# A change to a kernel

A Trainium2 kernel in Tile for eight cores. Each change is traced through the code before it is run; then its result is given, and at the end why.

## The inputs

From the reference program:

~~~python
D_MODEL = 1024
BATCH = 1
SEQ = 512
DEPTH = 1
CHUNK = 64
Q_BLOCK = 128
EPS = 1e-6
D_MIX = D_MODEL
SB_WIDTH = D_MIX // 2
SB_HEADS = 8
SB_HEAD_DIM = SB_WIDTH // SB_HEADS
GLA_WIDTH = D_MIX - SB_WIDTH
GLA_HEADS = 4
GLA_DV = GLA_WIDTH // GLA_HEADS
GLA_DK = GLA_DV // 2
GLA_KEY_WIDTH = GLA_HEADS * GLA_DK
GLA_GATE_RANK = 16
GLA_GATE_TAU = 16.0
IN_SIZES = (SB_WIDTH, SB_WIDTH, SB_WIDTH,
            GLA_KEY_WIDTH, GLA_KEY_WIDTH, GLA_WIDTH,
            GLA_GATE_RANK,
            GLA_WIDTH)
D_IN_PROJ = SB_WIDTH * 3 + GLA_KEY_WIDTH * 2 + GLA_WIDTH + GLA_GATE_RANK + GLA_WIDTH
PEER_HEADS = 8
PEER_N_KEYS = 128
PEER_N_EXPERTS = PEER_N_KEYS * PEER_N_KEYS
PEER_QUERY_DIM = 256
PEER_HALF = PEER_QUERY_DIM // 2
PEER_TOPK = 16
PEER_TOKEN_BLOCK = 128
kernel_name = "hybrid_sb_gla_peer_adaln_block"
_drawn_inputs = setup_float32
def setup_float32(seed: int = 0) -> dict:
    key = jax.random.key(0)
    ks = jax.random.split(key, 16)
    d = D_MODEL
    nrm = jax.random.normal
    return {
        "x": nrm(ks[0], (BATCH, SEQ, d), jnp.float32),
        "c": nrm(ks[1], (BATCH, d), jnp.float32),
        "w_ada": nrm(ks[2], (DEPTH, d, 6 * d), jnp.float32) * (0.5 * d ** -0.5),
        "b_ada": nrm(ks[3], (DEPTH, 6 * d), jnp.float32) * 0.05,
        "w_in": nrm(ks[4], (DEPTH, d, D_IN_PROJ), jnp.float32) * d ** -0.5,
        "w_gla_gate_up": nrm(ks[5], (DEPTH, GLA_GATE_RANK, GLA_KEY_WIDTH), jnp.float32) * GLA_GATE_RANK ** -0.5,
        "b_gla_gate": nrm(ks[6], (DEPTH, GLA_KEY_WIDTH), jnp.float32) * 0.1,
        "g_sb_norm": 1.0 + 0.02 * nrm(ks[7], (DEPTH, SB_WIDTH), jnp.float32),
        "g_gla_norm": 1.0 + 0.02 * nrm(ks[8], (DEPTH, GLA_WIDTH), jnp.float32),
        "w_out": nrm(ks[9], (DEPTH, D_MIX, d), jnp.float32) * D_MIX ** -0.5,
        "w_peer_q": nrm(ks[10], (DEPTH, d, PEER_HEADS * PEER_QUERY_DIM), jnp.float32) * d ** -0.5,
        "peer_keys_a": nrm(ks[11], (DEPTH, PEER_HEADS, PEER_N_KEYS, PEER_HALF), jnp.float32) * PEER_HALF ** -0.5,
        "peer_keys_b": nrm(ks[12], (DEPTH, PEER_HEADS, PEER_N_KEYS, PEER_HALF), jnp.float32) * PEER_HALF ** -0.5,
        "peer_u": nrm(ks[13], (DEPTH, PEER_N_EXPERTS, d), jnp.float32) * d ** -0.5,
        "peer_v": nrm(ks[14], (DEPTH, PEER_N_EXPERTS, d), jnp.float32) * PEER_HEADS ** -0.5,
        "g_final": 1.0 + 0.02 * nrm(ks[15], (d,), jnp.float32),
    }
def setup_float32(seed=0):
    import zlib
    import numpy as np
    out = dict(_drawn_inputs(seed))
    spreads = {}
    factors = {'b_gla_gate': 6.65,
     'g_sb_norm': 125.22,
     'g_gla_norm': 196.848,
     'g_final': 23.561,
     'w_peer_q': 8.0,
     'peer_keys_a': 8.0,
     'peer_keys_b': 8.0,
     'peer_u': 8.0,
     'peer_v': 8.0}
    for name, (base, spread) in spreads.items():
        noise = np.random.default_rng([zlib.crc32(name.encode()), seed]).standard_normal(out[name].shape)
        drawn = base * np.exp(spread * noise) if base else spread * noise
        out[name] = __import__('jax').numpy.asarray(drawn.astype(out[name].dtype))
    for name, factor in factors.items():
        out[name] = (out[name] * factor).astype(out[name].dtype)
    return out
def setup_inputs():
    return {k: jnp.asarray(v).astype(jnp.bfloat16) for k, v in setup_float32(0).items()}
~~~

## The kernel

This version passes the check below. Parts that the changes do not touch are left out, as marked.

~~~python
import math
import concourse.bass as bass
from concourse import mybir
from concourse.kernels.custom_comms.mesh import (
    tile_mesh_allgather_device,
    tile_mesh_alltoall_device,
)
AF = mybir.ActivationFunctionType
OP = mybir.AluOpType
AX = mybir.AxisListType
BF = mybir.dt.bfloat16
F16 = mybir.dt.float16
F32 = mybir.dt.float32
I32 = mybir.dt.int32
G = [list(range(8))]
# ... lines 16 to 18 left out
T = 512
D = 1024
GROUPS = [(0, 1, 16), (1, 1, 8), (2, 2, 5), (4, 4, 3), (8, 8, 1)]
NCAND = 54
DUMP = None
def input_shard_spec():
    return {
# ... lines 26 to 28 left out
        "b_gla_gate": (None, PAIR),
        "g_sb_norm": (None, ALL),
        "g_gla_norm": (None, ALL),
        "w_peer_q": (None, None, ALL),
        "peer_keys_a": (None, ALL, None, None),
        "peer_keys_b": (None, ALL, None, None),
# ... lines 35 to 43 stand in the diff
    def after(inst, ref):
        tc.add_manual_dep(inst.ins, ref.ins.name,
# ... lines 46 to 51 stand in the diff
            return psp.tile([128, n], dt, tag=tag, name="b" + tag, bufs={"z": 2, "g": 1, "t": 1, "pa": 2, "pb": 2}[tag])
        S.preload_act_table_set("natural_log_exp_and_others")
        identf = keep.tile([128, 128], F32, name="identf")
        ident16 = keep.tile([128, 128], F16, name="ident16")
        identb = keep.tile([128, 128], BF, name="identb")
        onesb = keep.tile([128, 128], BF, name="onesb")
        epst = keep.tile([128, 1], F32, name="epst")
        iota_i = keep.tile([128, 128], I32, name="iota_i")
        UT = keep.tile([128, 8, 2048], BF, name="UT")
        wout = keep.tile([128, 8, D], BF, name="wout", tag="wo")
        wq = keep.tile([128, 8, 256], BF, name="wq")
        keysT = keep.tile([128, 2, 128], F16, name="keysT")
        h2own = keep.tile([128, 2, 8, 32], F16, name="h2own")
        x1T = keep.tile([128, 2, 8, 32], F32, name="x1T")
        H2 = [keep.tile([128, 8, 8, 32], F16, name=f"H2{i}") for i in range(2)]
        modf = keep.tile([128, 48], F32, name="modf")
        PV = keep.tile([128, 64], F32, name="PV")
        SO = keep.tile([128, 2, 8, 32], F16, name="SO")
        RO = keep.tile([128, 2, 8, 32], F16, name="RO")
        P.memset(identf[:], 1.0)
        P.affine_select(out=identf[:], in_=identf[:], pattern=[[1, 128]], compare_op=OP.is_equal,
                        fill=0.0, base=0, channel_multiplier=-1)
        for idn in (identb, ident16):
            P.memset(idn[:], 1.0)
            P.affine_select(out=idn[:], in_=idn[:], pattern=[[1, 128]], compare_op=OP.is_equal,
# ... lines 77 to 80 left out
        def rsq(out, ssq, n, tmp):
            np_ = out.shape[0]
            S.activation(tmp, ssq, AF.Ln, bias=epst[0:np_], scale=1.0 / n)
            return S.activation(out, tmp, AF.Exp, scale=-0.5)
        def ut_block(j, us):
            for kk in range(2):
                b = bank("z", BF)
                for k4 in range(4):
                    for a2 in range(2):
                        k = kk * 4 + k4
                        PE.transpose(b[:, k4 * 256 + a2 * 128:k4 * 256 + (a2 + 1) * 128],
                                     us[j][:, a2, k * 128:(k + 1) * 128], identb[:])
                dst = UT[:, kk * 4:kk * 4 + 4, j * 256:(j + 1) * 256]
                src = b[:].rearrange("p (k e) -> p k e", k=4)
                if kk == 0:
                    S.copy(dst, src)
                else:
                    V.tensor_copy(dst, src)
        with tc.sbuf_pool(name="ph1", bufs=1) as p1:
# ... lines 100 to 107 left out
            wada2 = keep.tile([128, 4 * D], BF, name="wada2", tag="a1")
            xown = p1.tile([64, D], BF, name="xown")
            WS = p1.tile([128, 8, 320], BF, name="WS")
# ... lines 111 to 117 left out
            def prefetch(dst, src, depth=2, hold=None):
                d = nc.sync.dma_start(out=dst, in_=src)
                if hold is not None:
                    tc.add_manual_dep(d.ins, hold.ins.name,
                                      mybir.DependencyInfo(mybir.DependencyClass.Sync,
                                                           mybir.DependencyReason.DATA),
                                      reason="keep the queue free")
                if len(chain) >= depth:
                    tc.add_manual_dep(d.ins, chain[-depth].ins.name,
                                      mybir.DependencyInfo(mybir.DependencyClass.Sync,
                                                           mybir.DependencyReason.DATA),
                                      reason="prefetch depth")
                chain.append(d)
# ... lines 131 to 182 left out
            trin = p1.tile([128, 128], F16, name="trin")
            nones = p1.tile([128, 128], F16, name="nones")
            negm = p1.tile([128, 128], F16, name="negm")
            m01 = p1.tile([128, 128], mybir.dt.int16, name="m01")
# ... lines 187 to 201 left out
            cT = p1.tile([128, 1], F16, name="cT")
# ... lines 203 to 210 left out
            mall2 = p1.tile([128, 8, 32], F32, name="mall2")
# ... lines 212 to 219 left out
            hT = [p1.tile([128, 8, 256], F16, name=f"hT{i}") for i in range(2)]
# ... lines 221 to 232 left out
            def xpose(i):
# ... lines 234 to 238 left out
                seq.append(t_)
            xpose(0)
            wlT = p0.tile([16, D], BF, name="wlT")
            b = bank("pa", BF)
            for k in range(8):
                t_ = after(PE.transpose(b[0:16, k * 128:(k + 1) * 128], wlr[:, k], identb[:]), seq[-1])
            seq.append(t_)
            S.copy(wlT[:], b[0:16, :])
            xpose(1)
            tp = bank("t", BF)
            t_ = after(PE.transpose(tp[:, 0:64], PR[:], identb[0:64, 0:64]), seq[-1])
            seq.append(t_)
            S.copy(PV[:], tp[:, 0:64])
            xpose(2)
            b = bank("pa")
            for k in range(8):
                t_ = after(PE.matmul(b[:, k * 64:(k + 1) * 64], wlT[:, k * 128:(k + 1) * 128], wup[:],
                                     start=True, stop=True), seq[-1])
            seq.append(t_)
            S.activation(WZG[:, :, 0:64], b[:].rearrange("p (k c) -> p k c", k=8), AF.Copy, scale=-1.0)
            P.tensor_copy(WZG[:, :, 64:128], wgr[:])
            xpose(3)
            sc1 = p0.tile([128, 8], F32, name="sc1")
            sc2 = keep.tile([128, 8], F32, name="sc2")
# ... lines 263 to 275 stand in the diff
            az = pa.tile([64, T], F32, name="az")
            mz = pa.tile([64, T], F32, name="mz")
            bc = pa.tile([64, 4, 128], F32, name="bc")
            qT = pa.tile([64, T], F16, name="qT")
            kT = pa.tile([64, T], F16, name="kT")
            mq = pa.tile([64, 4], F32, name="mq")
            mk = pa.tile([64, 4], F32, name="mk")
            qg = pa.tile([64, 4, 128], F32, name="qg")
            kg = pa.tile([64, 4, 128], F32, name="kg")
            qb = pa.tile([64, 4, 128], BF, name="qb")
            kb = pa.tile([64, 4, 128], BF, name="kb")
            fe = pa.tile([64, 3], F32, name="fe")
            vs = pa.tile([128, 4, 64], F16, name="vs")
            vg = pa.tile([128, 4, 128], F16, name="vg")
            gr = pa.tile([64, T], F32, name="gr")
            ngr = pa.tile([64, T], F32, name="ngr")
            sq = pa.tile([64, T], BF, name="sq")
            lr_ = pa.tile([64, T], F32, name="lr_")
            kn = pa.tile([128, 3, 64], BF, name="kn")
            sc = pa.tile([128, 4, 128], F16, name="sc")
            kvs = pa.tile([64, 3, 128], F32, name="kvs")
# ... lines 297 to 304 left out
            bzg = bank("g")
            def flat(t, hf):
                return t[:, 2 * hf:2 * hf + 2].rearrange("p c t -> p (c t)")
            def proj(out, wt, hf, bias=None):
                for k in range(8):
                    m = PE.matmul(out, wt[:, k], hT[hf][:, k], start=(k == 0), stop=(k == 7 and bias is None))
# ... lines 311 to 333 stand in the diff
                proj(bp[:, 0:256], WS[:, :, 0:128], hf)
# ... lines 335 to 347 stand in the diff
                    PE.matmul(zz, kT[:, i * 128:(i + 1) * 128], qT[:, hf * 256 + q0:hf * 256 + 256],
                              start=(i % 2 == 0), stop=False, skip_group_check=True)
# ... lines 350 to 438 stand in the diff
                    cc_ = 2 * hf + c
# ... lines 440 to 451 stand in the diff
                pt = "pa" if hf == 0 else "pb"
                bm = [bank(pt) for _ in range(2)]
                for db in range(8):
                    b = bm[db % 2][:, (db // 2) * 32:(db // 2 + 1) * 32]
                    for r in range(8):
                        PE.matmul(b, wout[:, r, db * 128:(db + 1) * 128], RO[:, hf, r], start=(r == 0), stop=(r == 7))
                    V.scalar_tensor_tensor(x1T[:, hf, db], b, modf[:, 16 + db:17 + db], xoT[:, db, hf * 32:hf * 32 + 32],
                                           OP.mult, OP.add)
                S.activation(sq2[:, hf], x1T[:, hf], AF.Square)
                P.tensor_tensor(x1s[:, hf], x1T[:, hf], bcast(sc2[:]), OP.mult)
                b2 = bank(pt)
                for k in range(8):
                    PE.matmul(b2[:, 0:32], onesb[:], sq2[:, hf, k], start=(k == 0), stop=(k == 7))
                rsq(r2[:, hf], b2[:, 0:32], D, r2[:, hf])
# ... lines 466 to 597 stand in the diff
            NT = 16
            iota2 = p2.tile([128, 128, 16], F16, name="iota2")
            P.tensor_copy(iota2[:], iota_i[:].unsqueeze(2).to_broadcast([128, 128, 16]))
            def onehots(ch):
                A = p2.tile([128, 128, NT], F16, name="A", tag="A", bufs=2)
                B = p2.tile([128, 128, NT], F16, name="B", tag="B", bufs=2)
                def cb(x_):
                    o = (ch % 2) * NT
                    return AGB[ch // 2][:, x_, o:o + NT].unsqueeze(1).to_broadcast([128, 128, NT])
                V.tensor_tensor(A[:], iota2[:], cb(0), OP.is_equal)
                V.tensor_tensor(B[:], iota2[:], cb(1), OP.is_equal)
                V.tensor_tensor(A[:], A[:], cb(2), OP.mult)
                return A, B
            def gates(ch, fill):
                A, B = onehots(ch)
                for t4 in range(NT // 4):
                    b = bank("z")
                    for q in range(4):
                        t = t4 * 4 + q
                        PE.matmul(b[:, q * 128:(q + 1) * 128], B[:, :, t], A[:, :, t], start=True, stop=True)
                    S.copy(Gs[:, ch].rearrange("p s a t -> p t (s a)")[:, t4 * 4:t4 * 4 + 4],
                           b[:].rearrange("p (t e) -> p t e", t=4))
                    for _ in range(4):
                        next(fill, None)
                for _ in fill:
                    pass
                tile_mesh_alltoall_device(tc, Gr[:, ch].rearrange("p r a t -> p r (a t)"),
                                          Gs[:, ch].rearrange("p s a t -> p s (a t)"), replica_groups=G)
# ... lines 626 to 631 stand in the diff
                av = act[0][:, a4:a4 + 4]
                gl.append(after(S.activation(av, av, AF.Gelu), gl[0]))
            gates(0, u_steps(1, 1))
            gates(1, u_steps(1, 2))
            u_pair(1, 3)
            gates(2, u_steps(1, 4))
            gates(3, u_steps(1, 5))
            u_pair(1, 6)
            u_pair(1, 7)
            for ch in range(4):
                for a4 in range(0, 16, 4):
                    weigh(ch, a4)
# ... lines 644 to 649 stand in the diff
            sq3 = p2.tile([128, 2, 8, 32], BF, name="sq3")
            yo = p2.tile([128, 2, 8, 32], F32, name="yo")
            xg = p2.tile([128, 2, 8, 32], BF, name="xg")
            fs = p2.tile([32, 2, 4, 256], BF, name="fs")
            r3 = p2.tile([32, 2], F32, name="r3")
            r3a = [p2.tile([32, 8, 1], F32, name=f"r3a{i}") for i in range(2)]
            FO = [keep.tile([32, 8, 4, 256], BF, name="FO0", tag="wo"), p2.tile([32, 8, 4, 256], BF, name="FO1")]
            bss = bank("g")
            ov = outs[0][0].rearrange("(h r p) d -> h p r d", h=2, p=32)
            ring = [0]
            with tc.collective(replica_groups=G, shared_outs=[Yr[:], FO[0][:], FO[1][:], r3a[0][:], r3a[1][:]],
                               sems=10) as yc:
                incs = {}
                tot = [0, 0]
                def vmm(hf, dp):
                    b = bank(("pa", "pb")[ring[0] % 2])
                    ring[0] += 1
                    for d in range(2):
                        db = 2 * dp + d
                        for a in range(16):
                            PE.matmul(b[:, d * 256:(d + 1) * 256], VV[a // 2][:, a % 2, db * 128:(db + 1) * 128],
                                      act[hf][:, a].rearrange("p r t -> p (r t)"), start=(a == 0), stop=(a == 15))
                    S.copy(Ys[:, hf, dp].rearrange("p r d t -> p d r t"), b[:].rearrange("p (d r t) -> p d r t", d=2, r=8))
                    incs[hf, dp] = yc.remote_dma_broadcast_einops(
                        Yr[:, hf, dp], Ys[:, hf, dp].rearrange("p r d t -> p r (d t)"),
                        remote_sem=yc.sems[hf * 4 + dp], rearrange="R P S F -> S P R F")
                def post(hf, dp):
                    yc.wait_inc(yc.sems[hf * 4 + dp], incs[hf, dp], acquire=[Yr[:, hf, dp]])
# ... lines 678 to 695 left out
                    tot[hf] += yc.remote_dma_broadcast_einops(FO[hf][:, :, dp], fs[:, hf, dp], remote_sem=yc.sems[8 + hf],
                                                              repeat="R p f -> S p R f")
                    if dp == 3:
                        tot[hf] += yc.remote_dma_broadcast_einops(r3a[hf][:], r3[:, hf:hf + 1], remote_sem=yc.sems[8 + hf],
                                                                  repeat="R p f -> S p R f")
                def final(hf):
                    yc.wait_inc(yc.sems[8 + hf], tot[hf], acquire=[FO[hf][:], r3a[hf][:]])
# ... lines 703 to 723 left out
~~~

## The check

Each version is built for the chip and then run in the instruction-level simulator with its race detector on. The run must end, and the outputs must be finite and agree with the reference within bounds. A version can fail by a data race, a semaphore race, a deadlock, NaN or inf, wrong values, a read of memory that it has not written, or a refusal by the build. The simulator fills memory that was never written with NaN and refuses most reads of bytes that still belong to an earlier tile. Tile gives a tile its slot at its first write; tiles of one tag take their slots in the order in which the code first writes them, while other ready work may be reordered; a deadlock over slots is found when the kernel is built.

## Change 1, to the kernel above

~~~diff
--- before.py
+++ after.py
@@ -35,9 +35,21 @@
         "peer_u": (None, ALL, None),
         "peer_v": (None, ALL, None),
     }
+class InOrder:
+    def __init__(self, eng, link):
+        self.eng, self.link, self.on, self.last = eng, link, False, None
+    def __getattr__(self, name):
+        f = getattr(self.eng, name)
+        def call(*a, **k):
+            inst = f(*a, **k)
+            if hasattr(inst, "ins"):
+                if self.on and self.last is not None:
+                    self.link(inst, self.last)
+                self.last = inst
+            return inst
+        return call
 def kernel(tc, ins, outs):
     nc = tc.nc
-    V, S, P, PE = nc.vector, nc.scalar, nc.gpsimd, nc.tensor
     def dump(name, ap):
         if DUMP is not None:
             DUMP(tc, name, ap)
@@ -46,6 +58,10 @@
                           mybir.DependencyInfo(mybir.DependencyClass.NoSync, mybir.DependencyReason.DATA),
                           reason="order")
         return inst
+    V, S, P, PE = InOrder(nc.vector, after), InOrder(nc.scalar, after), nc.gpsimd, InOrder(nc.tensor, after)
+    def in_order(on, *engines):
+        for e in engines:
+            e.on = on
     with tc.sbuf_pool(name="keep", bufs=1) as keep, tc.psum_pool(name="ps", bufs=1) as psp:
         def bank(tag, dt=F32):
             n = 512 if dt == F32 else 1024
@@ -263,13 +279,16 @@
             V.tensor_reduce(modf[:, 0:16], mall1[:].rearrange("p r q -> p q r"), AX.X, OP.add)
             V.tensor_tensor(modf[:, 0:16], modf[:, 0:16], PV[:, 0:16], OP.add)
             V.tensor_scalar(sc1[:], modf[:, 8:16], 1.0, None, OP.add)
-            for hf in range(2):
+            in_order(True, V, S, PE)
+            def htile(hf):
                 for k in range(8):
                     src = xT[hf * 2 + k // 4][:, (k % 4) * 256:(k % 4 + 1) * 256]
                     if k % 2 == 0:
                         S.activation(hT[hf][:, k], src, AF.Identity, bias=modf[:, k:k + 1], scale=sc1[:, k:k + 1])
                     else:
                         V.tensor_scalar(hT[hf][:, k], src, sc1[:, k:k + 1], modf[:, k:k + 1], OP.mult, OP.add)
+            htile(0)
+            htile(1)
             p0c.__exit__(None, None, None)
             pac = tc.sbuf_pool(name="att", bufs=1, reuse_waits="tile")
             pa = pac.__enter__()
@@ -311,23 +330,28 @@
                 if bias is not None:
                     m = PE.matmul(out, bias, onerow[:, 0:256], start=False, stop=True)
                 return m
-            def mod2(ref):
+            def mod2():
                 mp2 = bank("t")
                 for q in range(32):
-                    after(PE.matmul(mp2[:, q:q + 1], wada2[:, q * 128:(q + 1) * 128], cT[:], start=True, stop=True), ref)
+                    PE.matmul(mp2[:, q:q + 1], wada2[:, q * 128:(q + 1) * 128], cT[:], start=True, stop=True)
                 V.tensor_copy(mpart[:, 16:48], mp2[:, 0:32])
                 tile_mesh_allgather_device(tc, mall2[:], mpart[:, 16:48], "R p f -> S p R f", replica_groups=G)
-                V.tensor_reduce(modf[:, 16:48], mall2[:].rearrange("p r q -> p q r"), AX.X, OP.add)
-                V.tensor_tensor(modf[:, 16:48], modf[:, 16:48], PV[:, 16:48], OP.add)
-                V.tensor_scalar(sc2[:], modf[:, 32:40], 1.0, None, OP.add)
+                yield
                 b = bank("t", BF)
                 for k in range(8):
                     PE.transpose(b[:, k * 64:(k + 1) * 64], xown[:, k * 128:(k + 1) * 128], identb[0:64, 0:64])
                 S.copy(xoT[:].rearrange("p k t -> p (k t)"), b[:, 0:512])
+                yield
+                V.tensor_reduce(modf[:, 16:48], mall2[:].rearrange("p r q -> p q r"), AX.X, OP.add)
+                V.tensor_tensor(modf[:, 16:48], modf[:, 16:48], PV[:, 16:48], OP.add)
+                V.tensor_scalar(sc2[:], modf[:, 32:40], 1.0, None, OP.add)
+                yield
             def attention(hf):
                 pt = "pa" if hf == 0 else "pb"
                 hs = slice(hf * 256, hf * 256 + 256)
                 cs = slice(2 * hf, 2 * hf + 2)
+                chunks = range(2 * hf, 2 * hf + 2)
+                nk = 2 * hf + 2
                 g_ = bzg[:, hs]
                 proj(g_, WZG, hf, brow[:])
                 bp = bank(pt)
@@ -335,13 +359,14 @@
                 S.activation(az[:, hs], g_[0:64], AF.Exp)
                 S.activation(az[:, hs], az[:, hs], AF.Ln, bias=1.0)
                 V.scalar_tensor_tensor(mz[:, hs], az[:, hs], 88.0, g_[0:64], OP.min, OP.max)
+                V.tensor_scalar(qT[:, hs], bp[0:64, 0:256], 0.125, None, OP.mult)
+                S.copy(kT[:, hs], bp[64:128, 0:256])
                 V.tensor_tensor_scan(flat(bc, hf), d0[:].rearrange("p c t -> p (c t)"), mz[:, hs], 0.0, OP.mult, OP.add)
-                S.activation(qT[:, hs], bp[0:64, 0:256], AF.Copy, scale=0.125)
-                S.copy(kT[:, hs], bp[64:128, 0:256])
                 proj(bp[:, 256:512], WGQK, hf)
+                yield 1
                 z = {}
                 zb = [bank("z") for _ in range(hf + 1)]
-                for i in range(2 * hf + 2):
+                for i in range(nk):
                     d = i - 2 * hf
                     q0 = 128 if d == 1 else 0
                     zz = zb[i // 2][:, (i % 2) * 256:(i % 2) * 256 + 256 - q0]
@@ -350,89 +375,88 @@
                     if d >= 0:
                         PE.matmul(zz[:, 0:128], ident16[:], negm[:], start=False, stop=False, skip_group_check=True)
                     z[i] = zz
-                sp, sps = {}, []
-                for i2 in range(hf + 1):
-                    n = 384 if i2 == hf else 512
-                    sl = pa.tile([128, n], F32, name="sl", tag="sl", bufs=2)
-                    s_ = pa.tile([128, n], F16, name=f"sp{hf}{i2}")
-                    S.activation(sl[:], zb[i2][:, 0:n], AF.Exp)
-                    S.activation(sl[:], sl[:], AF.Ln, bias=1.0)
-                    V.scalar_tensor_tensor(s_[:], sl[:], 88.0, zb[i2][:, 0:n], OP.min, OP.max)
-                    sp[2 * i2], sp[2 * i2 + 1] = s_[:, 0:256], s_[:, 256:n]
-                    sps.append(n)
+                b = bank("t")
+                for i in range(2):
+                    for k in range(8):
+                        PE.matmul(b[:, i * 192:i * 192 + 192], hT[hf][:, k, i * 128:(i + 1) * 128],
+                                  WS[:, k, 128:320], start=(k == 0), stop=(k == 7))
+                b3 = b[:, 0:384].rearrange("p (i c) -> p i c", i=2)
+                V.tensor_scalar(mk[:, cs], bc[:, cs, 63], -1.0 / 16, None, OP.mult)
                 V.tensor_scalar(mq[:, cs], bc[:, cs, 63], 1.0 / 16, math.log(0.125), OP.mult, OP.add)
-                V.tensor_scalar(mk[:, cs], bc[:, cs, 63], -1.0 / 16, None, OP.mult)
-                for c in range(2 * hf, 2 * hf + 2):
-                    S.activation(kg[:, c], bc[:, c], AF.Exp, scale=1.0 / 16, bias=mk[:, c:c + 1])
-                for c in range(2 * hf, 2 * hf + 2):
-                    S.activation(qg[:, c], bc[:, c], AF.Exp, scale=-1.0 / 16, bias=mq[:, c:c + 1])
                 f0, f1 = (0, 1) if hf == 0 else (1, 3)
                 V.tensor_tensor(fe[:, f0:f1], bc[:, f0:f1, 127], bc[:, f0:f1, 63], OP.subtract)
                 V.tensor_tensor(fe[:, f0:f1], fe[:, f0:f1], bc[:, f0 + 1:f1 + 1, 63], OP.add)
+                sp, sps, sls = {}, [], []
+                for i2 in range(hf + 1):
+                    n = 384 if i2 == hf else 512
+                    sl = pa.tile([128, n], F32, name="sl", tag="sl", bufs=3)
+                    S.activation(sl[:], zb[i2][:, 0:n], AF.Exp)
+                    sls.append(sl)
+                    sps.append(n)
+                    if i2 == hf:
+                        for c in chunks:
+                            S.activation(kg[:, c], bc[:, c], AF.Exp, scale=1.0 / 16, bias=mk[:, c:c + 1])
+                for i2 in range(hf + 1):
+                    S.activation(sls[i2][:], sls[i2][:], AF.Ln, bias=1.0)
+                V.scalar_tensor_tensor(flat(kb, hf), flat(kg, hf), 5.5e34, bp[64:128, 256:512], OP.min, OP.mult)
+                V.tensor_copy(vg[:, cs], b3[:, :, 64:192])
+                for i2 in range(hf + 1):
+                    n = sps[i2]
+                    s_ = pa.tile([128, n], F16, name=f"sp{hf}{i2}")
+                    V.scalar_tensor_tensor(s_[:], sls[i2][:], 88.0, zb[i2][:, 0:n], OP.min, OP.max)
+                    sp[2 * i2], sp[2 * i2 + 1] = s_[:, 0:256], s_[:, 256:n]
+                S.copy(vs[:, cs], b3[:, :, 0:64])
+                yield 2
+                for c in chunks:
+                    S.activation(qg[:, c], bc[:, c], AF.Exp, scale=-1.0 / 16, bias=mq[:, c:c + 1])
                 S.activation(fe[:, f0:f1], fe[:, f0:f1], AF.Exp, scale=-1.0 / 16)
-                V.scalar_tensor_tensor(flat(kb, hf), flat(kg, hf), 5.5e34, bp[64:128, 256:512], OP.min, OP.mult)
-                V.scalar_tensor_tensor(flat(qb, hf), flat(qg, hf), 5.5e34, bp[0:64, 256:512], OP.min, OP.mult)
-                b = bank("t")
-                for i in range(2):
-                    for k in range(8):
-                        lastv = PE.matmul(b[:, i * 192:i * 192 + 192], hT[hf][:, k, i * 128:(i + 1) * 128],
-                                          WS[:, k, 128:320], start=(k == 0), stop=(k == 7))
-                b3 = b[:, 0:384].rearrange("p (i c) -> p i c", i=2)
-                S.copy(vs[:, cs], b3[:, :, 0:64])
-                V.tensor_copy(vg[:, cs], b3[:, :, 64:192])
-                b = bank("t", BF)
+                bt = bank("t", BF)
                 kc = range(2) if hf == 0 else range(2, 3)
                 for c in kc:
-                    PE.transpose(b[:, (c - kc[0]) * 64:(c - kc[0] + 1) * 64], kb[:, c], identb[0:64, 0:64])
-                V.tensor_copy(kn[:, kc[0]:kc[-1] + 1].rearrange("p c d -> p (c d)"), b[:, 0:64 * len(kc)])
-                if hf == 0:
-                    mod2(lastv)
-                S.activation(ngr[:, hs], g_[64:128], AF.Exp, scale=-1.0)
-                S.activation(ngr[:, hs], ngr[:, hs], AF.Ln, bias=1.0)
-                S.activation(ngr[:, hs], ngr[:, hs], AF.Exp, scale=-1.0)
-                V.scalar_tensor_tensor(gr[:, hs], g_[64:128], PV[0:64, 57:58], ngr[:, hs], OP.mult, OP.mult)
+                    PE.transpose(bt[:, (c - kc[0]) * 64:(c - kc[0] + 1) * 64], kb[:, c], identb[0:64, 0:64])
+                V.scalar_tensor_tensor(flat(qb, hf), flat(qg, hf), 5.5e34, bp[0:64, 256:512], OP.min, OP.mult)
+                V.tensor_copy(kn[:, kc[0]:kc[-1] + 1].rearrange("p c d -> p (c d)"), bt[:, 0:64 * len(kc)])
+                yield 3
+                w = {}
+                for i2 in range(hf + 1):
+                    for i in (2 * i2, 2 * i2 + 1):
+                        q0 = 128 if i == nk - 1 else 0
+                        PE.matmul(z[i], trin[:], sp[i], start=False, stop=(i == nk - 1), skip_group_check=True)
+                        for j in range(i + 1, nk):
+                            o = 128 if (j == nk - 1) else 0
+                            PE.matmul(z[i][:, o - q0:256 - q0], nones[:], sp[j], start=False, stop=(j == nk - 1),
+                                      skip_group_check=True)
                 bsk = bank(pt)
-                for c in range(2):
-                    PE.matmul(bsk[:, c * 128:(c + 1) * 128], kb[:, 2 * hf + c], qb[:, 2 * hf + c], start=True, stop=True)
-                S.copy(flat(sc, hf), bsk[:, 0:256])
-                sci = sc[:, cs].bitcast(mybir.dt.int16)
-                V.tensor_tensor(sci, sci, m01[:].unsqueeze(1).to_broadcast([128, 2, 128]), OP.bitwise_and)
                 kvc = (0,) if hf == 0 else (1, 2)
                 for n_, c in enumerate(kvc):
                     PE.matmul(bsk[0:64, 256 + n_ * 128:384 + n_ * 128], kn[:, c], vg[:, c], start=True, stop=True)
+                for c in range(2):
+                    PE.matmul(bsk[:, c * 128:(c + 1) * 128], kb[:, 2 * hf + c], qb[:, 2 * hf + c], start=True, stop=True)
                 kv0, kv1 = bsk[0:64, 256:384], bsk[0:64, 384:512]
+                for i2 in range(hf + 1):
+                    n = sps[i2]
+                    wi_ = pa.tile([128, n], F16, name=f"w{hf}{i2}")
+                    S.activation(wi_[:], zb[i2][:, 0:n], AF.Exp)
+                    w[2 * i2], w[2 * i2 + 1] = wi_[:, 0:256], wi_[:, 256:n]
                 if hf == 0:
                     V.tensor_scalar(stb[:, 0], kv0, fe[:, 0:1], None, OP.mult)
-                    S.activation(kvs[:, 0], kv0, AF.Copy, scale=fe[:, 0:1])
                 else:
                     V.tensor_tensor(kvs[:, 1], kvs[:, 0], kv0, OP.add)
                     V.tensor_scalar(stb[:, 1], kvs[:, 1], fe[:, 1:2], None, OP.mult)
+                S.copy(flat(sc, hf), bsk[:, 0:256])
+                if hf:
                     V.scalar_tensor_tensor(kvs[:, 2], kvs[:, 1], fe[:, 1:2], kv1, OP.mult, OP.add)
                     V.tensor_scalar(stb[:, 2], kvs[:, 2], fe[:, 2:3], None, OP.mult)
-                nk = 2 * hf + 2
-                w = {}
-                for i2 in range(hf + 1):
-                    n = sps[i2]
-                    for i in (2 * i2, 2 * i2 + 1):
-                        zz = z[i]
-                        q0 = 128 if i == 2 * hf + 1 else 0
-                        PE.matmul(zz, trin[:], sp[i], start=False, stop=(i == nk - 1), skip_group_check=True)
-                        for j in range(i + 1, nk):
-                            o = 128 if (j == nk - 1) else 0
-                            PE.matmul(zz[:, o - q0:256 - q0], nones[:], sp[j], start=False, stop=(j == nk - 1),
-                                      skip_group_check=True)
-                    wi_ = pa.tile([128, n], F16, name=f"w{hf}{i2}")
-                    S.activation(wi_[:], zb[i2][:, 0:n], AF.Exp)
-                    w[2 * i2], w[2 * i2 + 1] = wi_[:, 0:256], wi_[:, 256:n]
+                sci = sc[:, cs].bitcast(mybir.dt.int16)
+                V.tensor_tensor(sci, sci, m01[:].unsqueeze(1).to_broadcast([128, 2, 128]), OP.bitwise_and)
+                yield 4
                 bo = bank(pt)
                 for i in range(nk):
                     q0 = 128 if i == nk - 1 else 0
                     PE.matmul(bo[0:64, q0:256], vs[:, i], w[i], start=(i == 0), stop=(i == nk - 1))
                 S.activation(sq[:, hs], bo[0:64, 0:256], AF.Square)
-                PE.matmul(bo[0:64, 256:512], onesb[0:64, 0:64], sq[:, hs], start=True, stop=True)
-                rsq(lr_[:, hs], bo[0:64, 256:512], 64, lr_[:, hs])
-                V.scalar_tensor_tensor(SO[0:64, hf].rearrange("p s j -> p (s j)"), bo[0:64, 0:256], PV[0:64, 56:57],
-                                       lr_[:, hs], OP.mult, OP.mult)
+                if hf == 0:
+                    V.tensor_scalar(kvs[:, 0], kv0, fe[:, 0:1], None, OP.mult)
                 bog = bank(pt)
                 for c in range(2):
                     o = bog[:, c * 128:(c + 1) * 128]
@@ -440,12 +464,21 @@
                     PE.matmul(o, vg[:, cc_], sc[:, cc_], start=True, stop=(cc_ == 0))
                     if cc_:
                         PE.matmul(o, stb[:, cc_ - 1], qb[:, cc_], start=False, stop=True)
+                PE.matmul(bo[0:64, 256:512], onesb[0:64, 0:64], sq[:, hs], start=True, stop=True)
                 S.activation(sqg[:, hs], bog[:, 0:256], AF.Square)
                 PE.matmul(bog[0:64, 256:512], onesb[:, 0:64], sqg[:, hs], start=True, stop=True)
+                S.activation(ngr[:, hs], g_[64:128], AF.Exp, scale=-1.0)
+                S.activation(ngr[:, hs], ngr[:, hs], AF.Ln, bias=1.0)
+                S.activation(ngr[:, hs], ngr[:, hs], AF.Exp, scale=-1.0)
+                rsq(lr_[:, hs], bo[0:64, 256:512], 64, lr_[:, hs])
+                V.scalar_tensor_tensor(gr[:, hs], g_[64:128], PV[0:64, 57:58], ngr[:, hs], OP.mult, OP.mult)
                 V.tensor_tensor(og[:, hs], bog[0:64, 0:256], gr[:, hs], OP.mult)
                 rsq(lg[:, hs], bog[0:64, 256:512], 128, lg[:, hs])
+                V.scalar_tensor_tensor(SO[0:64, hf].rearrange("p s j -> p (s j)"), bo[0:64, 0:256], PV[0:64, 56:57],
+                                       lr_[:, hs], OP.mult, OP.mult)
                 V.tensor_tensor(SO[64:128, hf].rearrange("p s j -> p (s j)"), og[:, hs], lg[:, hs], OP.mult)
                 tile_mesh_alltoall_device(tc, RO[:, hf], SO[:, hf], replica_groups=G)
+                yield 5
             def bcast(ap):
                 return ap.unsqueeze(2).to_broadcast([128, 8, 32])
             def mixed(hf):
@@ -466,132 +499,173 @@
                 V.tensor_tensor(x1s[:, hf], x1s[:, hf], r2[:, hf].unsqueeze(1).to_broadcast([128, 8, 32]), OP.mult)
                 V.tensor_tensor(h2own[:, hf], x1s[:, hf], bcast(modf[:, 24:32]), OP.add)
                 tile_mesh_allgather_device(tc, H2[hf][:], h2own[:, hf], "R p k t -> S p R k t", replica_groups=G)
-            attention(0)
+            act = [keep.tile([128, 16, 8, 32], F16, name=f"act{i}", tag=f"a{i}") for i in range(2)]
+            gl = []
+            def rt(ap):
+                return ap.rearrange("p (r t) -> p r t", r=8)
+            def u_steps(hf, a2):
+                b = bank("pa")
+                for d in range(2):
+                    a = 2 * a2 + d
+                    for k in range(8):
+                        PE.matmul(rt(b[:, d * 256:(d + 1) * 256]), UT[:, k, a * 128:(a + 1) * 128], H2[hf][:, :, k],
+                                  start=(k == 0), stop=(k == 7))
+                        if d == 1 and k == 7:
+                            dst = act[hf][:, 2 * a2:2 * a2 + 2].rearrange("p a r t -> p (a r t)")
+                            if hf == 0:
+                                S.copy(dst, b[:])
+                            else:
+                                gl.append(S.activation(dst, b[:], AF.Gelu))
+                        yield
+            def u_pair(hf, a2):
+                for _ in u_steps(hf, a2):
+                    pass
+            AGB = [keep.tile([128, 3, 32], F16, name=f"AGB{i}") for i in range(2)]
+            exps = []
+            def route(hf, pt):
+                qp = keep.tile([128, 2, 256], F16, name="qp", tag="qp")
+                pk = keep.tile([128, 4, 128], I32, name="pk", tag="pk")
+                vt = keep.tile([128, 2, 2, 16], F32, name="vt", tag="vt")
+                pkf = pk[:].bitcast(F32)
+                b = bank(pt)
+                for h in range(2):
+                    for k in range(8):
+                        PE.matmul(rt(b[:, h * 256:(h + 1) * 256]), wq[:, k, h * 128:(h + 1) * 128], H2[hf][:, :, k],
+                                  start=(k == 0), stop=(k == 7))
+                yield
+                S.copy(qp[:].rearrange("p h t -> p (h t)"), b[:])
+                b = bank(pt)
+                for h in range(2):
+                    for i in range(2):
+                        o = (h * 2 + i) * 128
+                        PE.matmul(b[:, o:o + 128], qp[:, h, i * 128:(i + 1) * 128], keysT[:, h], start=True, stop=True)
+                V.scalar_tensor_tensor(pk[:], b[:].bitcast(I32).rearrange("p (i k) -> p i k", i=4), -128,
+                                       iota_i[:].unsqueeze(1).to_broadcast([128, 4, 128]), OP.bitwise_and, OP.bitwise_or)
+                yield
+                vf = vt[:].rearrange("p h i k -> p (h i) k")
+                for i in range(4):
+                    tmp = keep.tile([128, 128], F32, name="mrt", tag="mrt", bufs=2)
+                    V.max(vf[:, i, 0:8], pkf[:, i])
+                    V.match_replace(tmp[:], vf[:, i, 0:8], pkf[:, i], -3.0e38)
+                    V.max(vf[:, i, 8:16], tmp[:])
+                    if i % 2:
+                        yield
+                vti = vt[:].bitcast(I32)
+                ia = keep.tile([128, 2, 16], I32, name="ia", tag="ia")
+                ib = keep.tile([128, 2, 16], I32, name="ib", tag="ib")
+                V.tensor_scalar(ia[:], vti[:, 0], 127, 7, OP.bitwise_and, OP.logical_shift_left)
+                V.tensor_scalar(ib[:], vti[:, 1], 127, None, OP.bitwise_and)
+                d1 = keep.tile([128, 2, 16], F32, name="d1", tag="d1")
+                d2 = keep.tile([128, 2, 16], F32, name="d2", tag="d2")
+                V.tensor_tensor(d1[:], vt[:, 0], vt[:, 0, :, 0:1].to_broadcast([128, 2, 16]), OP.subtract)
+                V.scalar_tensor_tensor(d2[:], vt[:, 1], -0.015625, vt[:, 1, :, 0:1].to_broadcast([128, 2, 16]),
+                                       OP.add, OP.subtract)
+                cd = keep.tile([128, 2, NCAND], F32, name="cd", tag="cd")
+                cc = keep.tile([128, 2, NCAND], I32, name="cc", tag="cc")
+                off = 0
+                for (i0, ni, nj) in GROUPS:
+                    m = ni * nj
+                    def view(t):
+                        return t[:, :, off:off + m].rearrange("p c (a b) -> p c a b", a=ni)
+                    def va(t):
+                        return t[:, :, i0:i0 + ni].unsqueeze(3).to_broadcast([128, 2, ni, nj])
+                    def vb(t):
+                        return t[:, :, 0:nj].unsqueeze(2).to_broadcast([128, 2, ni, nj])
+                    V.tensor_tensor(view(cd), va(d1), vb(d2), OP.add)
+                    V.tensor_tensor(view(cc), va(ia), vb(ib), OP.bitwise_or)
+                    off += m
+                cp = keep.tile([128, 2, NCAND], I32, name="cp", tag="cp")
+                yield
+                V.scalar_tensor_tensor(cp[:], cd[:].bitcast(I32), -16384, cc[:], OP.bitwise_and, OP.bitwise_or)
+                tt = keep.tile([128, 2, 16], F32, name="tt", tag="tt")
+                cpf = cp[:].bitcast(F32)
+                for i in range(2):
+                    tmp = keep.tile([128, NCAND], F32, name="mrc", tag="mrc", bufs=2)
+                    V.max(tt[:, i, 0:8], cpf[:, i])
+                    V.match_replace(tmp[:], tt[:, i, 0:8], cpf[:, i], -3.0e38)
+                    V.max(tt[:, i, 8:16], tmp[:])
+                tti = tt[:].bitcast(I32)
+                yield
+                xa = keep.tile([128, 2, 16], I32, name="xa", tag="xa")
+                xb = keep.tile([128, 2, 16], I32, name="xb", tag="xb")
+                xd = keep.tile([128, 2, 16], I32, name="xd", tag="xd")
+                X = keep.tile([128, 2, 3, 16], F16, name="X", tag="X")
+                V.tensor_scalar(xd[:], tti, -16384, None, OP.bitwise_and)
+                pe_ = keep.tile([128, 2, 16], F32, name="pe_", tag="pe_")
+                exps.append(S.activation(pe_[:], xd[:].bitcast(F32), AF.Exp))
+                V.tensor_scalar(xa[:], tti, 16256, 7, OP.bitwise_and, OP.logical_shift_right)
+                V.tensor_scalar(xb[:], tti, 127, None, OP.bitwise_and)
+                V.tensor_copy(X[:, :, 0], xa[:])
+                V.tensor_copy(X[:, :, 1], xb[:])
+                zs = keep.tile([128, 2], F32, name="zs", tag="zs")
+                V.tensor_reduce(zs[:], pe_[:], AX.X, OP.add)
+                V.reciprocal(zs[:], zs[:])
+                V.tensor_tensor(X[:, :, 2], pe_[:], zs[:].unsqueeze(2).to_broadcast([128, 2, 16]), OP.mult)
+                yield
+                b = bank("t", F16)
+                for i in range(2):
+                    PE.transpose(b[0:48, i * 128:(i + 1) * 128], X[:, i].rearrange("p x k -> p (x k)"), ident16[:])
+                T2 = keep.tile([48, 8, 32], F16, name="T2", tag="T2", bufs=2)
+                V.tensor_copy(T2[:].rearrange("p r j -> p (r j)"), b[0:48, 0:256])
+                with tc.collective(replica_groups=G, shared_outs=[AGB[hf][:]], sems=1) as c_:
+                    (recv,) = c_.sems
+                    inc = 0
+                    for x_ in range(3):
+                        inc += c_.remote_dma_broadcast_einops(AGB[hf][:, x_], T2[16 * x_:16 * x_ + 16], remote_sem=recv,
+                                                              rearrange="R k S j -> S (R k) j")
+                    c_.wait_inc(recv, inc, acquire=[AGB[hf][:]])
+                yield
+            def load_v(j):
+                v_ = keep.tile([128, 2, D], BF, name=f"VV{j}", tag=f"u{j}")
+                prefetch(v_[:], Vr[:, 2 * j:2 * j + 2])
+                VV.append(v_)
+            VV = []
+            A, B, M = attention(0), attention(1), mod2()
+            next(A)
+            next(A)
+            next(M)
+            next(B)
+            next(A)
+            next(A)
+            next(B)
+            next(A)
+            next(M)
+            next(B)
+            next(M)
             mixed(0)
+            next(B)
             b = bank("t", BF)
             for h in range(2):
                 PE.transpose(b[:, h * 128:(h + 1) * 128], keys[:, h], identb[:])
             V.tensor_copy(keysT[:].rearrange("p h k -> p (h k)"), b[:, 0:256])
-            attention(1)
+            ut_block(0, un)
+            next(B)
+            ut_block(1, un)
+            RA = route(0, "pa")
+            next(RA)
+            ut_block(2, un)
+            next(RA)
             mixed(1)
+            u_pair(0, 0)
+            next(RA)
+            RB = route(1, "pb")
+            for j in range(1, 8):
+                if j + 2 < 8:
+                    ut_block(j + 2, un)
+                u_pair(0, j)
+                next(RA, None)
+                if j == 4:
+                    next(RB)
+                    next(RB)
+                if j > 4:
+                    next(RB, None)
             pac.__exit__(None, None, None)
-        act = [keep.tile([128, 16, 8, 32], F16, name=f"act{i}", tag=f"a{i}") for i in range(2)]
-        gl = []
-        def rt(ap):
-            return ap.rearrange("p (r t) -> p r t", r=8)
-        def u_steps(hf, a2):
-            b = bank("pa")
-            for d in range(2):
-                a = 2 * a2 + d
-                for k in range(8):
-                    PE.matmul(rt(b[:, d * 256:(d + 1) * 256]), UT[:, k, a * 128:(a + 1) * 128], H2[hf][:, :, k],
-                              start=(k == 0), stop=(k == 7))
-                    if d == 1 and k == 7:
-                        dst = act[hf][:, 2 * a2:2 * a2 + 2].rearrange("p a r t -> p (a r t)")
-                        if hf == 0:
-                            S.copy(dst, b[:])
-                        else:
-                            gl.append(S.activation(dst, b[:], AF.Gelu))
-                    yield
-        def u_pair(hf, a2):
-            for _ in u_steps(hf, a2):
+            for _ in RA:
                 pass
-        AGB = [keep.tile([128, 3, 32], F16, name=f"AGB{i}") for i in range(2)]
-        exps = []
-        def route(hf, pt):
-            qp = keep.tile([128, 2, 256], F16, name="qp", tag="qp")
-            pk = keep.tile([128, 4, 128], I32, name="pk", tag="pk")
-            vt = keep.tile([128, 2, 2, 16], F32, name="vt", tag="vt")
-            pkf = pk[:].bitcast(F32)
-            b = bank(pt)
-            for h in range(2):
-                for k in range(8):
-                    PE.matmul(rt(b[:, h * 256:(h + 1) * 256]), wq[:, k, h * 128:(h + 1) * 128], H2[hf][:, :, k],
-                              start=(k == 0), stop=(k == 7))
-            S.copy(qp[:].rearrange("p h t -> p (h t)"), b[:])
-            b = bank(pt)
-            for h in range(2):
-                for i in range(2):
-                    o = (h * 2 + i) * 128
-                    PE.matmul(b[:, o:o + 128], qp[:, h, i * 128:(i + 1) * 128], keysT[:, h], start=True, stop=True)
-            V.scalar_tensor_tensor(pk[:], b[:].bitcast(I32).rearrange("p (i k) -> p i k", i=4), -128,
-                                   iota_i[:].unsqueeze(1).to_broadcast([128, 4, 128]), OP.bitwise_and, OP.bitwise_or)
-            vf = vt[:].rearrange("p h i k -> p (h i) k")
-            for i in range(4):
-                tmp = keep.tile([128, 128], F32, name="mrt", tag="mrt", bufs=2)
-                V.max(vf[:, i, 0:8], pkf[:, i])
-                V.match_replace(tmp[:], vf[:, i, 0:8], pkf[:, i], -3.0e38)
-                V.max(vf[:, i, 8:16], tmp[:])
-            vti = vt[:].bitcast(I32)
-            ia = keep.tile([128, 2, 16], I32, name="ia", tag="ia")
-            ib = keep.tile([128, 2, 16], I32, name="ib", tag="ib")
-            V.tensor_scalar(ia[:], vti[:, 0], 127, 7, OP.bitwise_and, OP.logical_shift_left)
-            V.tensor_scalar(ib[:], vti[:, 1], 127, None, OP.bitwise_and)
-            d1 = keep.tile([128, 2, 16], F32, name="d1", tag="d1")
-            d2 = keep.tile([128, 2, 16], F32, name="d2", tag="d2")
-            V.tensor_tensor(d1[:], vt[:, 0], vt[:, 0, :, 0:1].to_broadcast([128, 2, 16]), OP.subtract)
-            V.scalar_tensor_tensor(d2[:], vt[:, 1], -0.015625, vt[:, 1, :, 0:1].to_broadcast([128, 2, 16]),
-                                   OP.add, OP.subtract)
-            cd = keep.tile([128, 2, NCAND], F32, name="cd", tag="cd")
-            cc = keep.tile([128, 2, NCAND], I32, name="cc", tag="cc")
-            off = 0
-            for (i0, ni, nj) in GROUPS:
-                m = ni * nj
-                def view(t):
-                    return t[:, :, off:off + m].rearrange("p c (a b) -> p c a b", a=ni)
-                def va(t):
-                    return t[:, :, i0:i0 + ni].unsqueeze(3).to_broadcast([128, 2, ni, nj])
-                def vb(t):
-                    return t[:, :, 0:nj].unsqueeze(2).to_broadcast([128, 2, ni, nj])
-                V.tensor_tensor(view(cd), va(d1), vb(d2), OP.add)
-                V.tensor_tensor(view(cc), va(ia), vb(ib), OP.bitwise_or)
-                off += m
-            cp = keep.tile([128, 2, NCAND], I32, name="cp", tag="cp")
-            V.scalar_tensor_tensor(cp[:], cd[:].bitcast(I32), -16384, cc[:], OP.bitwise_and, OP.bitwise_or)
-            tt = keep.tile([128, 2, 16], F32, name="tt", tag="tt")
-            cpf = cp[:].bitcast(F32)
-            for i in range(2):
-                tmp = keep.tile([128, NCAND], F32, name="mrc", tag="mrc", bufs=2)
-                V.max(tt[:, i, 0:8], cpf[:, i])
-                V.match_replace(tmp[:], tt[:, i, 0:8], cpf[:, i], -3.0e38)
-                V.max(tt[:, i, 8:16], tmp[:])
-            tti = tt[:].bitcast(I32)
-            xa = keep.tile([128, 2, 16], I32, name="xa", tag="xa")
-            xb = keep.tile([128, 2, 16], I32, name="xb", tag="xb")
-            xd = keep.tile([128, 2, 16], I32, name="xd", tag="xd")
-            X = keep.tile([128, 2, 3, 16], F16, name="X", tag="X")
-            V.tensor_scalar(xd[:], tti, -16384, None, OP.bitwise_and)
-            pe_ = keep.tile([128, 2, 16], F32, name="pe_", tag="pe_")
-            exps.append(S.activation(pe_[:], xd[:].bitcast(F32), AF.Exp))
-            V.tensor_scalar(xa[:], tti, 16256, 7, OP.bitwise_and, OP.logical_shift_right)
-            V.tensor_scalar(xb[:], tti, 127, None, OP.bitwise_and)
-            V.tensor_copy(X[:, :, 0], xa[:])
-            V.tensor_copy(X[:, :, 1], xb[:])
-            zs = keep.tile([128, 2], F32, name="zs", tag="zs")
-            V.tensor_reduce(zs[:], pe_[:], AX.X, OP.add)
-            V.reciprocal(zs[:], zs[:])
-            V.tensor_tensor(X[:, :, 2], pe_[:], zs[:].unsqueeze(2).to_broadcast([128, 2, 16]), OP.mult)
-            b = bank("t", F16)
-            for i in range(2):
-                PE.transpose(b[0:48, i * 128:(i + 1) * 128], X[:, i].rearrange("p x k -> p (x k)"), ident16[:])
-            T2 = keep.tile([48, 8, 32], F16, name="T2", tag="T2", bufs=2)
-            V.tensor_copy(T2[:].rearrange("p r j -> p (r j)"), b[0:48, 0:256])
-            with tc.collective(replica_groups=G, shared_outs=[AGB[hf][:]], sems=1) as c_:
-                (recv,) = c_.sems
-                inc = 0
-                for x_ in range(3):
-                    inc += c_.remote_dma_broadcast_einops(AGB[hf][:, x_], T2[16 * x_:16 * x_ + 16], remote_sem=recv,
-                                                          rearrange="R k S j -> S (R k) j")
-                c_.wait_inc(recv, inc, acquire=[AGB[hf][:]])
-        route(0, "pa")
-        VV = []
-        for j in range(8):
-            ut_block(j, un)
-            u_pair(0, j)
-            v_ = keep.tile([128, 2, D], BF, name=f"VV{j}", tag=f"u{j}")
-            prefetch(v_[:], Vr[:, 2 * j:2 * j + 2])
-            VV.append(v_)
-        route(1, "pb")
+            for j in range(8):
+                load_v(j)
+            for _ in RB:
+                pass
         with tc.sbuf_pool(name="ph2", bufs=1, reuse_waits="tile") as p2:
             Gs = keep.tile([128, 4, 8, 16, 16], F16, name="Gs", tag="wo")
             Gr = p2.tile([128, 4, 8, 16, 16], F16, name="Gr")
@@ -626,6 +700,7 @@
             def weigh(ch, a4):
                 av = act[ch // 2][:, a4:a4 + 4, :, (ch % 2) * 16:(ch % 2 + 1) * 16]
                 return V.tensor_tensor(av, av, Gr[:, ch, :, a4:a4 + 4].rearrange("p r a t -> p a r t"), OP.mult)
+            in_order(False, S)
             u_pair(1, 0)
             after(gl[0], exps[1])
             for a4 in range(0, 16, 4):
@@ -644,6 +719,7 @@
             pre = S.preload_act_table_set("natural_log_exp_and_others")
             for g_ in gl:
                 after(pre, g_)
+            in_order(False, V, PE)
             Ys = p2.tile([128, 2, 4, 8, 2, 32], BF, name="Ys")
             Yr = p2.tile([128, 2, 4, 8, 64], BF, name="Yr")
             x2 = p2.tile([128, 2, 8, 32], F32, name="x2")
~~~

### Trace

1. The diff, hunk by hunk.
 - `InOrder` wraps vector, scalar and tensor; while `on`, each call gets a NoSync edge to the previous call on that engine.
 - `htile(0)`, `htile(1)`: the same hT writes, with ordering switched on just before.
 - `mod2` becomes a generator: tag "t" twice, mall2, modf, sc2, xoT.
 - `attention` becomes a generator with five yields. Operations are reordered, "sl" goes from 2 to 3 bufs, qT and kvs[:,0] move from ScalarE to VectorE.
 - `act`, `u_steps`, `route`, AGB and the VV loads move inside ph1; `route` becomes a generator.
 - A driver interleaves A, B, M, RA, RB, `ut_block`, `u_pair`.
 - Ordering goes off for S before `u_pair(1, 0)`, and for V and PE after the preload.

2. Does the driver reach every piece of every generator? The order is A1 A2 M1 B1 A3 A4 B2 A5 M2 B3 M3 mixed(0) B4 keys ut0 B5 ut1 RA1 ut2 RA2 mixed(1) u0 RA3, then the loop. A and B get five nexts for five yields, M three for three. `route` has eight yields: matmul, pk, i=1, i=3, candidates, top-k, X, collective. RA gets 4 at j=1, 5 at j=2, 6 at j=3, 7 at j=4, 8 at j=5, and `next(RA, None)` absorbs the rest. RB gets 1 and 2 at j=4, 3 to 5 at j=5 to 7, and `for _ in RB` drains 6 to 8. Nothing is dropped.

3. With PE, S and V chained in code order, does a PSUM slot wait point forward? Banks are z 2, g 1, t 1, pa 2, pb 2: eight. Tag t in order:
 - A2's b (freed by `S.copy(vs...)` and `V.tensor_copy(vg...)` in A2), then M1's mp2 (freed by the mpart copy).
 - A3's bt (kn copy), B2's b (vs, vg), M2's b (xoT copy), B3's bt (kn), keys, RA8, RB8.
 Each release is emitted before the next first write.

4. Tag pa. A1 bp is last read by the qb line in A3. A4 bsk takes the second slot. A5 bo takes bp's slot. A5 bog needs bsk free, and bsk's last reader is `V.tensor_scalar(kvs[:, 0], kv0, ...)`, which stands before `bog = bank(pt)`. Had it stayed after the bog matmuls the chain would close a cycle; here it does not. mixed(0) takes bo's and bog's slots, whose last readers (SO, og, rsq) are in A5; b2 follows bm[0]. RA1 takes bm[1]'s slot, RA2 takes b2's, u0 takes RA1's after the qp copy, and u1 takes RA2's after the pk operation.

5. Tag pb: B1 bp (last read B3), B4 bsk (last read B4), B5 bo and bog, mixed(1)'s bm pair and b2, then RB1 and RB2 at j=4. All backward. Tag z: A2 takes one; B2 takes two, the second needing A's bank, whose last reader is the exp in A4, before B2. `ut_block(0)` needs both B banks, last read by exps in B4, before it.

6. Do chains cross between engines? In A2, V runs mk, mq, fe, kb, vg, s_; S runs exp, kg, ln, vs. kg needs mk, which V issues first; kb needs kg; s_ needs ln, which S reaches without needing kb or vg. In A5, S runs sq, sqg, ngr, lr_, lg; V runs kvs, gr, og, SO, SO; PE runs bo, bog, then the sq sums. Each dependency goes to an earlier-coded instruction, so the union of edges follows code order and is acyclic.

7. Are accumulation bits preserved by the interleaving? A's z bank gets its `start=(i % 2 == 0)` matmul in A2 and its trin and nones matmuls in A4; M1 writes t, B1 writes g and pb, A3 writes t, so nothing else starts in that z bank. B's two z banks stay open from B2 to B4; A5, M2, B3 and mixed(0) use pa and t. The Trainium skill's PSUM page says `first_mm` clears bits of the whole bank, not data. B1's proj starts in bzg while A's half is still to be read by ngr; A's group is closed, so its data stays.

8. For i=3 in B4, q0=128, z[3] and sp[3] are both 128 wide. For i=2, j=3, o=128, giving z[2][:,128:256]. For i=0, j=3 the same slice applies. Shapes agree, and all sp tiles are written in B2.

9. Values written before read: kvs[:,0] is written in A5, read in B4. fe[:,0] gets its exp in A3, read in A4. fe[:,1:3] gets its exp in B3, read in B4; bc chunks 2 and 3 come from B1. modf[:,16:48] and sc2 come in M3, before mixed(0); mall2 is gathered in M1. xoT comes in M2. keysT comes before RA2.

10. Is UT ready for each pair? Blocks 0, 1, 2 precede u0; the loop adds block 3 before u1 up to block 7 before u5. u7 reads columns 1792 to 2047, block 7. VV tiles under `u{j}` are loaded after every `un` read, so each slot's release is earlier.

11. Single-buffer tags between RA and RB: qp is last read in RA2, written by RB at j=4. pk is last read at RA4 (j=1), rewritten at j=4. vt is last read in RA5 (j=2), rewritten at j=5. cd and cc are read in RA6 (j=3), rewritten at j=7. X is read by RA8 at j=5, rewritten after the loop. No reversal. "sl" has three tiles and three slots.

12. New operands: qT and kvs[:,0] use VectorE tensor_scalar with one PSUM input and an SBUF output, which the Trainium skill's PSUM page allows. The fe scalar is [64,1] at partition 0.

13. Phase two: `after(gl[0], exps[1])` comes with S released, and exps[1] was emitted in RB7; V and PE still follow code order, with A and B one-hots at two slots each. Collective order is as before: mod2, alltoall 0, gather 0, alltoall 1, gather 1, route 0, route 1.

14. Space: act's tags a0 and a1 and route's tags were already in keep. "sl" grows by 2 KiB in att. ph1's full size is left out, so no total can be formed.

15. Nothing found stands as a fault. The riskiest new access is A5's bog taking bsk's bank under strict engine order, closed by the kvs[:,0] line coded before it. The residual risk is space and unseen uses of the wrapped engines. The forecast is that the version will pass.

Verdict before the run: it passes the check (chance of passing: 80 in 100).

### Result

The version passed the check.

## Why change 1 passed

A near version deadlocked:

~~~text
concourse.bass_interp.DeadlockException: Deadlock detected!
Tile bt_465 (needed by I-466, InstMatmult from kernel.py::44) is waiting for a slot of tag 't' of pool 'ps' (bufs=1); all of that tag's slots are held by bt_435.
Tile VV0_1370 (needed by I-1371, InstDMACopy from kernel.py::135) is waiting for a slot of tag 'u0' of pool 'keep' (bufs=1); all of that tag's slots are held by un0_186.
Tile VV1_1372 (needed by I-1373, InstDMACopy from kernel.py::135) is waiting for a slot of tag 'u1' of pool 'keep' (bufs=1); all of that tag's slots are held by un1_188.
If the tiles on a line above must be live at the same time, raise bufs= for their tag or give some of them another tag.
[cut]
~~~

From that version to this one:

~~~diff
--- before.py
+++ after.py
@@ -406,9 +406,9 @@
                     V.scalar_tensor_tensor(s_[:], sls[i2][:], 88.0, zb[i2][:, 0:n], OP.min, OP.max)
                     sp[2 * i2], sp[2 * i2 + 1] = s_[:, 0:256], s_[:, 256:n]
+                S.copy(vs[:, cs], b3[:, :, 0:64])
                 yield 2
                 for c in chunks:
                     S.activation(qg[:, c], bc[:, c], AF.Exp, scale=-1.0 / 16, bias=mq[:, c:c + 1])
                 S.activation(fe[:, f0:f1], fe[:, f0:f1], AF.Exp, scale=-1.0 / 16)
-                S.copy(vs[:, cs], b3[:, :, 0:64])
                 bt = bank("t", BF)
                 kc = range(2) if hf == 0 else range(2, 3)
~~~

The tightest place is tag "t", which has one slot. The bank `b` of `attention(0)`'s second piece is followed by `mp2 = bank("t")`, because the driver runs `next(A)`, `next(A)`, `next(M)`, `next(B)`, `next(A)`. `b` is freed by its last readers, `V.tensor_copy(vg[:, cs], ...)` and `S.copy(vs[:, cs], b3[:, :, 0:64])`. Here both stand before `yield 2`, so the release is coded before mp2's first write.

In the near version the copy stood in the third piece. `InOrder` then put it behind the ScalarE calls of `next(B)`, beginning with `S.activation(az[:, hs], g_[0:64], AF.Exp)`. That call needs `proj(g_, WZG, hf, brow[:])`, which is chained on TensorE behind mp2's matmuls, and those wait for the copy's release: a cycle.

The message names bt_465, needed by I-466, waiting on bt_435. Likely these are mp2 and `b`: 27 instructions and two tiles of the second piece fill ids 436 to 464. The VV0 and VV1 lines are likely a consequence, since the `un` readers sit behind the stuck TensorE chain. The rule comes from the code and the message: with in-order chains, a slot's last reader must not be chained behind work that itself waits for the slot's next writer.

On a chip. No chip run of this version is shown, and a pass in the simulator leaves that open.

The trace in hindsight. The forecast was right. Step 3 decided it: it walks tag "t" in driver order and names both copies that free `b` within A2, the position that the near version changed.

Step 4 is false in "Had it stayed after the bog matmuls the chain would close a cycle". In the old code the kvs[:,0] line stood before `bo`. Placed directly behind the bog loop it would close no cycle (not run): the VectorE call before it is the last `s_` call of B2, which the driver runs between A4 and A5 and which needs nothing from bog. Step 15 repeats this in naming bog as the riskiest access; mp2 was the tighter one.

Step 14 rests on left-out lines for ph1's size. The build settles the space doubt.

To carry over. When generators are interleaved and each engine is chained in code order, check for every single-slot PSUM tag that all readers of a bank are coded before the yield after which another generator takes that tag.
